# A change to a kernel

A Trainium2 kernel in raw Bass. Each change is traced through the code before it is run; then its result is given, and at the end why.

## The inputs

From the reference program:

~~~python
D_MODEL = 2048
BATCH = 1
SEQ = 256
DEPTH = 2
MIX_WIDTH = D_MODEL
HEAD_DIM = 128
ATTN_WIDTH = MIX_WIDTH // 2
N_HEADS = ATTN_WIDTH // HEAD_DIM
POOL_WIDTH = MIX_WIDTH - ATTN_WIDTH
POOL_WINDOWS = (2, 4, 8, 16)
N_POOL_GROUPS = len(POOL_WINDOWS)
POOL_GROUP = POOL_WIDTH // N_POOL_GROUPS
IN_WIDTH = 3 * ATTN_WIDTH + POOL_WIDTH
DILATED_CONFIGS = ((128, 1), (512, 4), (2048, 16))
Q_BLOCK = 64
ROPE_DIM = HEAD_DIM // 4
ROPE_THETA = 500000.0
D_FF = 4 * D_MODEL
EPS = 1e-6
NEG_BIG = -1e30
kernel_name = "hybrid_dilated_attn_multiscale_pool_encoder"
_drawn_inputs = setup_inputs
def setup_inputs(seed: int = 0) -> dict:
    key = jax.random.key(seed)
    ks = jax.random.split(key, 16)
    f32 = jnp.float32
    def gain(k, n):
        return 1.0 + 0.05 * jax.random.normal(k, (DEPTH, n), f32)
    x = jax.random.normal(ks[0], (BATCH, SEQ, D_MODEL), f32)
    positions = jnp.broadcast_to(jnp.arange(SEQ, dtype=jnp.int32), (BATCH, SEQ))
    return {
        "x": x,
        "positions": positions,
        "g_mix_pre": gain(ks[1], D_MODEL),
        "w_in": jax.random.normal(ks[2], (DEPTH, D_MODEL, IN_WIDTH), f32) * D_MODEL ** -0.5,
        "g_attn_out": gain(ks[3], ATTN_WIDTH),
        "w_pool": jax.random.normal(ks[4], (DEPTH, N_POOL_GROUPS, POOL_GROUP, POOL_GROUP), f32) * POOL_GROUP ** -0.5,
        "pool_scale": 1.0 + 0.1 * jax.random.normal(ks[5], (DEPTH, POOL_WIDTH), f32),
        "g_pool_out": gain(ks[6], POOL_WIDTH),
        "w_out": jax.random.normal(ks[7], (DEPTH, MIX_WIDTH, D_MODEL), f32) * MIX_WIDTH ** -0.5,
        "g_mix_post": gain(ks[8], D_MODEL),
        "g_ffn_pre": gain(ks[9], D_MODEL),
        "w_up": jax.random.normal(ks[10], (DEPTH, D_MODEL, D_FF), f32) * D_MODEL ** -0.5,
        "w_down": jax.random.normal(ks[11], (DEPTH, D_FF, D_MODEL), f32) * D_FF ** -0.5,
        "g_ffn_post": gain(ks[12], D_MODEL),
    }
def setup_inputs(seed=0):
    import zlib
    import numpy as np
    out = dict(_drawn_inputs(seed))
    spreads = {}
    factors = {}
    for name, (base, spread) in spreads.items():
        noise = np.random.default_rng([zlib.crc32(name.encode()), seed]).standard_normal(out[name].shape)
        drawn = base * np.exp(spread * noise) if base else spread * noise
        out[name] = __import__('jax').numpy.asarray(drawn.astype(out[name].dtype))
    for name, factor in factors.items():
        out[name] = (out[name] * factor).astype(out[name].dtype)
    return out
~~~

## The kernel

This version passes the check below. Parts that the changes do not touch are left out, as marked.

~~~python
import numpy as np
import concourse.bass as bass
from concourse import mybir
F32 = mybir.dt.float32
F32R = mybir.dt.float32r
I32 = mybir.dt.int32
ALU = mybir.AluOpType
ACT = mybir.ActivationFunctionType
AX = mybir.AxisListType
P = 128
D = 2048
SEQ = 256
DEPTH = 2
T = SEQ // P
HALF_W = D // 2
HEADS = HALF_W // 128
WINDOWS = (2, 4, 8, 16)
GROUP = HALF_W // len(WINDOWS)
D_FF = 4 * D
ROPE = 32
THETA = 500000.0
EPS = 1e-6
NEG_BIG = -1e30
CH = 512
KT = D // P
PAIRS = 4
FF_GROUPS = D_FF // D
UNITS_A = 8
CHUNKS = D // CH
# ... lines 30 to 33 left out
HU_LAYER = HU_F + FF_GROUPS * HU_GROUP
ACC_B1 = UNITS_A
# ... lines 36 to 65 stand in the diff
T_INIT = 2 * CHUNKS
def trunc_bits(v, bits):
    m, e = np.frexp(v)
    return float(np.ldexp(np.trunc(np.ldexp(m, bits)), int(e) - bits))
def build(nc, x_in, positions, g_mix_pre, w_in, g_attn_out, w_pool, pool_scale, g_pool_out,
# ... lines 71 to 73 left out
        at = top[0]
# ... lines 75 to 77 left out
    def at(name, shape, dtype, offset):
        return nc.alloc_sbuf_tensor_at(name, shape, dtype, offset=offset)
    def own(name, shape, dtype=F32):
        return at(name, shape, dtype, region(4 * int(np.prod(shape[1:]))))
# ... lines 82 to 92 left out
    o_sqsum = at("o_sqsum", [P, 2 * SEQ], F32, r_h + 14336)
    r_f = region(2 * 4 * KT * SEQ)
# ... lines 95 to 112 stand in the diff
    xg = at("xg", [P, XG_SLOTS, CH], F32, r_xg)
# ... lines 114 to 131 stand in the diff
    den = own("den", [P, HEADS, T])
    rden = own("rden", [P, HEADS, T])
    minus_half = own("minus_half", [P, 2])
    minus_one = own("minus_one", [P, 1])
    ones = own("ones", [P, 1])
# ... lines 137 to 141 left out
    acc_pair = [nc.alloc_psum_tensor(f"acc_pair{t}", [P, 2, CH], F32) for t in range(T)]
    acc_bank = [pair[:, 0, :] for pair in acc_pair]
    s_bank = [pair[:, 1, :] for pair in acc_pair]
    t_bank = [nc.alloc_psum_tensor(f"t_bank{n}", [P, CH], F32) for n in range(2)]
    o_bank = nc.alloc_psum_tensor("o_bank", [P, CH], F32)
    ssa_bank = nc.alloc_psum_tensor("ssa_bank", [P, CH], F32)
    sem = nc.alloc_semaphore
    gains_loaded, others_loaded, pos_loaded = (sem("gains_loaded"), sem("others_loaded"),
                                               sem("pos_loaded"))
# ... lines 151 to 157 stand in the diff
    acc_done = sem("acc_done")
    acc_free = [sem(f"acc_free{t}") for t in range(T)]
    tb_done = [sem(f"tb_done{n}") for n in range(2)]
    tb_free = [sem(f"tb_free{n}") for n in range(2)]
    x_ready, xg_ready = sem("x_ready"), sem("xg_ready")
# ... lines 163 to 177 stand in the diff
    o_done, o_squared, o_summed = sem("o_done"), sem("o_squared"), sem("o_summed")
    ssa_done = sem("ssa_done")
    def h_cols(t):
        return slice(t * P, (t + 1) * P)
    def c_cols(c):
        return slice(c * CH, (c + 1) * CH)
    ld = bass.ds
# ... lines 185 to 190 left out
    def result_stands(eng, t, result, hu):
        if t == 0:
            eng.wait_ge(acc_done, result + 1)
        else:
            eng.wait_ge(w_used, RING + PAIRS * hu + PAIRS)
    with nc.Block() as block:
        @block.sync
        def _(sp):
            x_rows = x_in[0].rearrange("(t p) d -> t p d", p=P)
            sp.dma_start(x[:, 0, 0:D // 2], x_rows[0][:, 0:D // 2]).then_inc(x_loaded[0], 16)
            def load_half(w, l, row, col, hu):
                for p in range(PAIRS):
                    sp.wait_ge(lo_made, hu * PAIRS + p + 1)
                    src = w[ld(l, 1), ld(row + p * 2 * P, 2 * P), ld(col, CH)]
                    sp.dma_start(raw[:, p, :].rearrange("p (k c) -> p k c", k=2),
                                 src.rearrange("a (k p) c -> p (a k) c", p=P)
                                 ).then_inc(raw_loaded[p], 16)
            def load_unit(w, l, row, col, hu):
                load_half(w, l, row, col, hu)
                load_half(w, l, row + HALF_W, col, hu + 1)
            def load_post_row(g, l):
                src = g[ld(l, 1), :].to_broadcast([P, D])
                sp.dma_start(post_row[:, :], src).then_inc(post_row_loaded, 16)
            def load_group(l, g):
                hu = l * HU_LAYER + HU_F + g * HU_GROUP
                with sp.Fori(0, CHUNKS) as u:
# ... lines 217 to 226 stand in the diff
                row += n
            sp.dma_start(pos_i[:, :], positions[0].rearrange("(t p) -> p t", p=P),
                         allow_slow_non_contiguous=True).then_inc(pos_loaded, 16)
# ... lines 230 to 245 stand in the diff
                with sp.Fori(0, CHUNKS) as c:
                    load_half(w_out, l, HALF_W, c * CH, hu + HU_B1 + c)
# ... lines 248 to 251 left out
                sp.wait_ge(post_ready, T_INIT + l * 4 * CHUNKS + 2 * CHUNKS)
# ... lines 253 to 255 left out
            for t in range(T):
                for c in range(CHUNKS):
                    sp.wait_ge(x_ready, 16 * DEPTH + t * CHUNKS + c + 1)
# ... lines 259 to 261 left out
        def _(pe):
# ... lines 263 to 337 left out
            pe.sem_inc(w_used, RING)
            for n in range(2):
                pe.sem_inc(acc_free[n], 1)
            pe.wait_ge(ident_made, 2)
            pe.wait_ge(gains_loaded, 16)
            pe.transpose(s_bank[0][:, 0:2 * KT], rows_mix[:, :], ident[0:2 * KT, 0:2 * KT]
# ... lines 344 to 351 stand in the diff
                a0 = l * ACC_LAYER
                xg0 = XG_SLOTS + l * XG_LAYER
                h_before = h_first_unit(l, 0)
                def first_before(n, p):
# ... lines 356 to 358 left out
                    if (n, p) == (1, 3):
                        if l < 1:
# ... lines 361 to 404 stand in the diff
                    for e in range(2):
# ... lines 406 to 413 stand in the diff
                                    t_bank[e][:, n * SEQ + t * P:n * SEQ + (t + 1) * P],
                                    proj[:, first_unit + h // 4, t, h_cols(h % 4)], ident[:, :])
                        tr.then_inc(tb_done[e], 1)
                def scores(c):
# ... lines 418 to 424 stand in the diff
                            mm = pe.matmul(s_bank[e][:, t * SEQ:(t + 1) * SEQ],
                                           qk_t[:, e, h_cols(t)], qk_t[:, e, SEQ:2 * SEQ],
                                           start=True, stop=True)
                        mm.then_inc(s_done, 1)
# ... lines 429 to 438 left out
                def mix_values(c):
                    if c == 0:
                        for t in range(T):
                            pe.wait_ge(acc_free[t], a0 + 8 + 1)
                    else:
                        pe.wait_ge(xg_ready, l * XG_LAYER + XG_O + c)
                        pe.wait_ge(o_squared, l * 4 + c)
                    for e in range(2):
                        h = 2 * c + e
                        pe.wait_ge(tb_free[e], l * 8 + 2 * c + 2)
                        for kt in range(T):
                            mm = pe.matmul(o_bank[:, e * SEQ:(e + 1) * SEQ],
                                           proj[:, 6 + h // 4, kt, h_cols(h % 4)],
                                           probs_t[:, e, kt, :], start=kt == 0, stop=kt == 1)
# ... lines 453 to 487 stand in the diff
                            pair(t, p, hu0 + HU_B1 + c, c % 2, f_hi, f_lo, 8, acc_bank[t],
                                 True, True, a0 + ACC_B1 + c)
# ... lines 490 to 561 left out
        def _(act):
            def split_hi(hu, half, which=range(PAIRS)):
                for p in which:
                    act.wait_ge(raw_loaded[p], hu * 16 + 16)
                    act.wait_ge(w_used, hu * PAIRS + p + 1)
                    act.copy(w_hi[:, half * PAIRS + p, :], raw[:, p, :]).then_inc(hi_made, 1)
# ... lines 568 to 573 left out
            def stationary_hi(i, dst, slot, k):
                act.wait_ge(xg_ready, i + 1)
                act.copy(dst, xg[:, slot, :].rearrange("p (k n) -> p k n", k=k)).then_inc(st_hi, 1)
# ... lines 577 to 582 left out
            def h_squares(l, h, t):
                for c in range(CHUNKS):
                    i = t * CHUNKS + c
                    act.wait_ge(x_ready, l * 16 + 8 * h + i + 1)
                    if h or i:
                        act.wait_ge(sq_done, l * SQ_LAYER + (0, SQ_H2)[h] + i)
                    act.activation(junk[:, :], x[:, t, c_cols(c)], ACT.Square,
                                   accum_out=ss_x[:, t, c:c + 1]).then_inc(sq_done, 1)
# ... lines 591 to 595 left out
            def take_proj(l, u, t):
                act.wait_ge(rstd_ready, T + l * RS_LAYER + RS_X1 + t + 1)
                result_stands(act, t, l * ACC_LAYER + u, l * HU_LAYER + u * 2 + 1)
                act.mul(proj_out(u, t), acc_bank[t][:, :], rstd[:, COL_X1 + t:COL_X1 + t + 1]
# ... lines 600 to 606 stand in the diff
                          ).then_inc(gains_loaded, 16)
            act.dma_start(x[:, 0, D // 2:], x_rows[0][:, D // 2:]).then_inc(x_loaded[1], 16)
            act.wait_ge(ones_made, 1)
            act.copy(warm[:, :], ones[:, :]).then_inc(warm_done, 1)
            act.wait_ge(gain_ready, 1)
# ... lines 612 to 618 left out
            for l in range(DEPTH):
                hu0 = l * HU_LAYER
                a0 = l * ACC_LAYER
                xg0 = l * XG_LAYER
                h_first_unit(l, 0, hu0)
                take_proj(l, 0, 0)
# ... lines 625 to 631 stand in the diff
                    take_proj(l, u, 1)
                if l < 1:
                    act.wait_ge(angle_ready, 1)
                    act.activation(sin_t[:, :, :], rt[0][:, :, :], ACT.Sin
# ... lines 636 to 661 stand in the diff
                        act.copy(qk_t[:, e, :], t_bank[e][:, :]).then_inc(tb_free[e], 1)
# ... lines 663 to 747 left out
                def turned_unit(g, u, hu):
                    turned_hi(g, u, 0)
                    split_hi(hu + 2, 0)
                    split_hi(hu + 3, 1)
                    turned_hi(g, u, 1)
# ... lines 753 to 794 left out
        def _(dve):
            def split_lo(hu, half, which=range(PAIRS)):
                for p in which:
                    dve.wait_ge(hi_made, hu * PAIRS + p + 1)
                    slot = half * PAIRS + p
                    dve.tensor_tensor(w_lo[:, slot, :], raw[:, p, :],
                                      w_hi[:, slot, :].bitcast(F32), ALU.subtract
                                      ).then_inc(lo_made, 1)
            def scaled(i, slot, bank, g, k):
                dve.wait_ge(st_lo, i + 1)
                dve.tensor_tensor(
                    xg[:, slot, :].rearrange("p (k n) -> p k n", k=k),
                    bank[:, :].rearrange("p (k n) -> p k n", k=k),
                    gain[:, g:g + k, None].to_broadcast([P, k, CH // k]), ALU.mult
                    ).then_inc(xg_ready, 1)
            def mean(col, src):
                dve.tensor_scalar(src, src, 1.0 / D, EPS, ALU.mult, ALU.add,
                                  accum_out=mean_sq[:, col:col + 1]).then_inc(mean_ready, 1)
            def add_posts(l, h, which):
                for i in which:
# ... lines 815 to 823 stand in the diff
                for i in which:
                    t, c = i // CHUNKS, i % CHUNKS
                    g = (G_MIX, G_FFN)[h] + 4 * c
                    for n in range(2):
                        dve.wait_ge(h_hi_made, h_pair(l, h, i) + 2)
                        for j in (2 * n, 2 * n + 1):
                            lo = dve.scalar_tensor_tensor(
# ... lines 831 to 834 left out
                        lo.then_inc(h_lo_made, 1)
# ... lines 836 to 859 left out
            dve.wait_ge(gain_ready, 1)
            dve.wait_ge(x_loaded[1], 16)
            dve.sem_inc(x_ready, 2)
# ... lines 863 to 871 left out
            dve.sem_inc(x_ready, 4)
# ... lines 873 to 890 stand in the diff
                a0 = l * ACC_LAYER
                xg0 = l * XG_LAYER
                if l > 0:
                    h_first_unit(l, 0, hu0)
# ... lines 895 to 905 stand in the diff
                    qk = proj[:, 2:6, t, :].rearrange("p u (h d) -> p u h d", d=P)
# ... lines 907 to 912 left out
                    for n, (a, b) in enumerate(((x1, cs), (x2, sn), (x2, cs), (x1, sn))):
                        dve.tensor_tensor(rope_tmp[:, n], a, b, ALU.mult).then_inc(rope_step, 1)
                    dve.wait_ge(rope_step, step + 4)
                    dve.tensor_tensor(x1, rope_tmp[:, 0], rope_tmp[:, 1], ALU.subtract
                                      ).then_inc(rope_step, 1)
# ... lines 918 to 947 stand in the diff
                        dve.wait_ge(s_done, l * HEADS + h + 1)
                        if c > 0:
                            dve.wait_ge(tb_done[e], l * TB_LAYER + TB_QK + 2 * c)
                        dve.scalar_tensor_tensor(
                            probs[:, e].rearrange("p t n -> p (t n)"), s_bank[e][:, :],
                            float(P) ** -0.5, bias[:, :, :].rearrange("p t n -> p (t n)"),
                            ALU.mult, ALU.add).then_inc(score_ready, 1)
# ... lines 955 to 1055 left out
                def group(g, first, last):
                    hu = hu0 + HU_F + g * HU_GROUP
                    def turned_unit(u):
                        turned_square(g, u, 0)
                        split_lo(hu + u * 2 + 2, 0, (0,))
                        turned_lo(g, u, 0)
                        split_lo(hu + u * 2 + 2, 0, (1, 2, 3))
                        split_lo(hu + u * 2 + 3, 1, (0, 1, 2))
                        turned_square(g, u, 1)
                        split_lo(hu + u * 2 + 3, 1, (3,))
                        turned_lo(g, u, 1)
# ... lines 1067 to 1075 left out
                    if first:
                        dve.wait_ge(rstd_ready, T + l * RS_LAYER + RS_X2 + T)
# ... lines 1078 to 1081 left out
                        down_sum(g, c, 1, first)
                    if not last:
# ... lines 1084 to 1090 stand in the diff
                    down_sum(g, c, 0, first)
                    mean_post(SQ_F, ff_order(0, c), COL_POST2, 0)
                    add_posts(l + 1, 0, range(4))
                    if l < DEPTH - 1:
                        dve.wait_ge(gain_ready, 4 + 2 * l + 2)
# ... lines 1096 to 1101 stand in the diff
                        split_lo(hu + HU_GROUP + 1, 1, (0,))
                    mean_post(SQ_F, ff_order(1, c), COL_POST2, 1)
# ... lines 1104 to 1113 left out
        def _(pool):
            def stationary_lo(i, hi, lo, slot, k):
                pool.wait_ge(st_hi, i + 1)
                pool.tensor_tensor(lo, xg[:, slot, :].rearrange("p (k n) -> p k n", k=k),
                                   hi.bitcast(F32), ALU.subtract).then_inc(st_lo, 1)
# ... lines 1119 to 1126 left out
            def post_gain(l, h, t, c):
                pool.wait_ge(sq_done, l * SQ_LAYER + (SQ_F, SQ_B2)[h]
                             + (ff_order, mix_order)[h](t, c) + 1)
                part = acc[:, t, c_cols(c)]
                pool.tensor_tensor(part, part, post_row[:, c_cols(c)], ALU.mult
                                   ).then_inc(post_ready, 1)
# ... lines 1133 to 1143 left out
            def step(ins):
                steps[0] += 1
                ins.then_inc(table_step, 1)
                pool.wait_ge(table_step, steps[0])
# ... lines 1148 to 1196 left out
            def bias_table():
# ... lines 1198 to 1214 left out
                for n in (2, 3):
                    step(pool.tensor_scalar(m, c, float(n), float(np.log(n)), ALU.is_equal,
# ... lines 1217 to 1256 stand in the diff
                                  f_lo[:, 2 * c:2 * c + 2, :], c % 2, 2)
                root(l, RS_A, COL_A, 2)
# ... lines 1259 to 1268 left out
                for c in range(CHUNKS - 1):
                    for t in range(T):
                        post_gain(l, 0, t, c)
# ... lines 1272 to 1278 stand in the diff
    import concourse.bacc as bacc
# ... lines 1280 to 1291 left out
~~~

## The check

Each version is built for the chip and then run in the instruction-level simulator with its race detector on. The run must end, and the outputs must be finite and agree with the reference within bounds. A version can fail by a data race, a semaphore race, a deadlock, NaN or inf, wrong values, a read of memory that it has not written, or a refusal by the build. The simulator fills memory that was never written with NaN and refuses most reads of bytes that still belong to an earlier tile.

## Change 1, to the kernel above

~~~diff
--- before.py
+++ after.py
@@ -36,30 +36,25 @@
 ACC_B2 = ACC_B1 + CHUNKS
 ACC_F = ACC_B2 + CHUNKS
 ACC_LAYER = ACC_F + FF_GROUPS * 2 * CHUNKS
-TB_Y = 4
-TB_QK = 6
-TB_H2 = 14
-TB_F = 18
+TB_QK = 4
+TB_H2 = 12
+TB_F = 16
 TB_LAYER = TB_F + 1
-XG_Y = 0
-XG_O = 4
-XG_LAYER = 8
-SQ_Y = 8
-SQ_B2 = 10
-SQ_H2 = 18
-SQ_F = 26
-SQ_LAYER = 34
+XG_O = 0
+XG_LAYER = 4
+SQ_B2 = 8
+SQ_H2 = 16
+SQ_F = 24
+SQ_LAYER = 32
 RS_X1, RS_P, RS_A, RS_POST1, RS_X2, RS_POST2 = 0, 2, 3, 4, 6, 8
 RS_LAYER = 10
 COL_X1, COL_P, COL_A, COL_POST1, COL_X2, COL_POST2 = 0, 2, 4, 6, 8, 10
-G_MIX, G_FFN, G_ATTN, G_POOL, G_LAYER = 0, 16, 32, 40, 48
-Y_ORDER = [(0, 0), (1, 0), (0, 1), (1, 1)]
+G_MIX, G_FFN, G_ATTN, G_POOL, G_SCALE, G_LAYER = 0, 16, 32, 40, 48, 56
 def mix_order(t, c):
     return 4 * (c // 2) + 2 * t + c % 2
 def ff_order(t, c):
     return 2 * c + t
-BAND = P + max(WINDOWS) // 2
-BAND_AT = SEQ - BAND
+EDGE = max(WINDOWS) // 2
 RING = 2 * PAIRS
 RAW = PAIRS
 XG_SLOTS = 2
@@ -95,18 +90,22 @@
     f_hi = at("f_hi", [P, KT, SEQ], F32R, r_f)
     f_lo = at("f_lo", [P, KT, SEQ], F32R, r_f + 4 * KT * SEQ)
     w_pool_s = at("w_pool_s", [P, len(WINDOWS) * 2, GROUP], F32, r_f)
-    scale_row = at("scale_row", [P, HALF_W], F32, r_f + 4 * KT * SEQ)
+    r_u = r_f + 4 * 8 * SEQ
+    wide_row = SEQ + 2 * EDGE
+    u_sum = [at(f"u_sum{n}", [P, 2, wide_row], F32, r_u + 8 * wide_row * n) for n in range(2)]
+    rstd_row = at("rstd_row", [P, SEQ], F32, r_u + 16 * wide_row)
+    u_t = at("u_t", [P, 8, wide_row], F32, r_u + 16 * wide_row + 4 * SEQ)
+    y_sq = at("y_sq", [P, 2, 2 * SEQ], F32, r_f + 4 * KT * SEQ)
+    y_sum = at("y_sum", [P, 2 * SEQ], F32, r_f + 4 * KT * SEQ + 16 * SEQ)
     r_acc = region(4 * T * D)
     acc = at("acc", [P, T, D], F32, r_acc)
     pooled_t = at("pooled_t", [P, 2 * len(WINDOWS), SEQ], F32, r_acc)
-    tmp_i = at("tmp_i", [P, T, SEQ], I32, r_acc)
-    tmp = [at(f"tmp{n}", [P, T, SEQ], F32, r_acc + 2048 * (n + 1)) for n in range(3)]
+    tmp_i = at("tmp_i", [P, T, SEQ], I32, r_acc + 4 * D)
+    tmp = [at(f"tmp{n}", [P, T, SEQ], F32, r_acc + 4 * D + 2048 * (n + 1)) for n in range(3)]
     r_qkv = region(4 * 6 * T * CH)
     assert r_qkv == r_acc + 4 * T * D
     proj = at("proj", [P, UNITS_A, T, CH], F32, r_acc + 4 * D)
-    y = at("y", [P, 2, T, CH], F32, r_acc + 4 * D)
     junk = at("junk", [P, CH], F32, r_qkv + 4 * T * CH)
-    junk_y = at("junk_y", [P, 2, CH], F32, r_acc)
     act_f = at("act_f", [P, T, CH], F32, r_qkv)
     post_row = own("post_row", [P, D])
     r_xg = region(4 * XG_SLOTS * CH)
@@ -114,18 +113,17 @@
     rope_tmp = at("rope_tmp", [P, 4, 4, 4, ROPE // 2], F32, r_xg)
     ident = own("ident", [P, P])
     bias = own("bias", [P, T, SEQ])
-    band = own("band", [P, len(WINDOWS), T, BAND])
+    over_count = own("over_count", [P, len(WINDOWS), SEQ])
     rows_mix = at("rows_mix", [2 * KT, P], F32, r_f)
-    rows_others = at("rows_others", [4 * KT, P], F32, r_f + 4 * P)
+    rows_others = at("rows_others", [5 * KT, P], F32, r_f + 4 * P)
     gains_d = own("gains_d", [P, 2, DEPTH + 1, KT])
-    gains_half = own("gains_half", [P, 2, DEPTH + 1, KT // 2])
+    gains_half = own("gains_half", [P, 3, DEPTH + 1, KT // 2])
     gain = own("gain", [P, G_LAYER])
     cos_t = own("cos_t", [P, T, ROPE // 2])
     sin_t = own("sin_t", [P, T, ROPE // 2])
     pos_i = own("pos_i", [P, T], I32)
     ss_x = own("ss_x", [P, T, CHUNKS])
     ss_post = own("ss_post", [P, T, CHUNKS])
-    ss_p = own("ss_p", [P, T])
     mean_sq = own("mean_sq", [P, 12])
     rstd = own("rstd", [P, 12])
     neg_max = own("neg_max", [P, HEADS, T])
@@ -151,7 +149,7 @@
     ones_made, warm_done = sem("ones_made"), sem("warm_done")
     x_loaded = [sem(f"x_loaded{n}") for n in range(3)]
     raw_loaded = [sem(f"raw_loaded{p}") for p in range(RAW)]
-    pool_w_loaded, scale_loaded = sem("pool_w_loaded"), sem("scale_loaded")
+    pool_w_loaded = sem("pool_w_loaded")
     post_row_loaded = sem("post_row_loaded")
     stored = sem("stored")
     hi_made, lo_made, w_used = sem("hi_made"), sem("lo_made"), sem("w_used")
@@ -163,15 +161,17 @@
     st_hi, st_lo = sem("st_hi"), sem("st_lo")
     h_hi_made, h_lo_made = sem("h_hi_made"), sem("h_lo_made")
     sq_done, mean_ready, rstd_ready = sem("sq_done"), sem("mean_ready"), sem("rstd_ready")
-    post_ready = sem("post_ready")
+    post_ready, last_ready = sem("post_ready"), sem("last_ready")
     f_ready, fhi_made, flo_made = sem("f_ready"), sem("fhi_made"), sem("flo_made")
     setup_done, gains_turned, gains_ready, gain_ready = (sem("setup_done"), sem("gains_turned"),
                                                          sem("gains_ready"), sem("gain_ready"))
-    ident_made, table_step, band_ready, bias_ready = (sem("ident_made"), sem("table_step"),
-                                                      sem("band_ready"), sem("bias_ready"))
+    ident_made, table_step, count_ready, bias_ready = (sem("ident_made"), sem("table_step"),
+                                                      sem("count_ready"), sem("bias_ready"))
     angle_ready, rope_table_ready = sem("angle_ready"), sem("rope_table_ready")
-    pooled_done, pooled_ready, y_done, y_ready = (sem("pooled_done"), sem("pooled_ready"),
-                                                  sem("y_done"), sem("y_ready"))
+    row_done, row_ready = sem("row_done"), sem("row_ready")
+    u_step, pooled_ready, y_done = sem("u_step"), sem("pooled_ready"), sem("y_done")
+    y_squared, y_hi_made, y_lo_made = sem("y_squared"), sem("y_hi_made"), sem("y_lo_made")
+    y_summed, ssy_done = sem("y_summed"), sem("ssy_done")
     rope_step = sem("rope_step")
     s_done, score_ready, max_ready = sem("s_done"), sem("score_ready"), sem("max_ready")
     exp_done, rden_ready, prob_ready = sem("exp_done"), sem("rden_ready"), sem("prob_ready")
@@ -217,10 +217,10 @@
                     load_unit(w_up, l, 0, g * D + u * CH, hu + u * 2)
                 with sp.Fori(0, CHUNKS) as c:
                     load_unit(w_down, l, g * D, c * CH, hu + 2 * CHUNKS + c * 2)
-            load_half(w_in, 0, 0, 3 * HALF_W, 0)
+            load_half(w_in, 0, 0, 0, 0)
             sp.dma_start(x[:, 1, :], x_rows[1]).then_inc(x_loaded[2], 16)
             row = 0
-            for g in (g_ffn_pre, g_attn_out, g_pool_out):
+            for g in (g_ffn_pre, g_attn_out, g_pool_out, pool_scale):
                 n = DEPTH * g.shape[1] // P
                 sp.dma_start(rows_others[row:row + n, :], g.rearrange("l (k p) -> (l k) p", p=P)
                              ).then_inc(others_loaded, 16)
@@ -230,16 +230,15 @@
             for l in range(DEPTH):
                 hu = l * HU_LAYER
                 if l > 0:
-                    load_half(w_in, l, 0, 3 * HALF_W, hu)
-                load_half(w_in, l, HALF_W, 3 * HALF_W, hu + 1)
-                load_unit(w_in, l, 0, 3 * HALF_W + CH, hu + 2)
+                    load_half(w_in, l, 0, 0, hu)
+                load_half(w_in, l, HALF_W, 0, hu + 1)
+                load_unit(w_in, l, 0, 3 * HALF_W, hu + 2)
                 sp.wait_ge(acc_done, l * ACC_LAYER + 1)
                 sp.dma_start(w_pool_s[:, :, :],
                              w_pool[ld(l, 1)].rearrange("a g (c p) d -> p (a g c) d", p=P)
                              ).then_inc(pool_w_loaded, 16)
-                sp.dma_start(scale_row[:, :], pool_scale[ld(l, 1), :].to_broadcast([P, HALF_W])
-                             ).then_inc(scale_loaded, 16)
-                with sp.Fori(0, 6) as u:
+                load_unit(w_in, l, 0, 3 * HALF_W + CH, hu + 4)
+                with sp.Fori(1, 6) as u:
                     load_unit(w_in, l, 0, u * CH, hu + 4 + u * 2)
                 sp.wait_ge(post_ready, T_INIT + l * 4 * CHUNKS)
                 load_post_row(g_mix_post, l)
@@ -344,8 +343,8 @@
                          ).then_inc(gains_turned, 1)
             h_turns(0, 0, (0, 1))
             def others_turn():
-                pe.wait_ge(others_loaded, 16 * 3)
-                pe.transpose(s_bank[1][:, 0:4 * KT], rows_others[:, :], ident[0:4 * KT, 0:4 * KT]
+                pe.wait_ge(others_loaded, 16 * 4)
+                pe.transpose(s_bank[1][:, 0:5 * KT], rows_others[:, :], ident[0:5 * KT, 0:5 * KT]
                              ).then_inc(gains_turned, 1)
             for l in range(DEPTH):
                 hu0 = l * HU_LAYER
@@ -361,44 +360,36 @@
                             others_turn()
                     h_before(n, p)
                 unit(hu0, a0, h_hi, h_lo, first_before)
-                with pe.Fori(1, 6) as u:
+                def spread_rstd(n, p):
+                    if (n, p) == (0, 2):
+                        pe.wait_ge(rstd_ready, T + l * RS_LAYER + RS_X1 + T)
+                        for t in range(T):
+                            mm = pe.matmul(o_bank[:, h_cols(t)],
+                                           rstd[:, COL_X1 + t:COL_X1 + t + 1].to_broadcast([P, P]),
+                                           ident[:, :], start=True, stop=True)
+                        mm.then_inc(row_done, 1)
+                turned_unit(hu0 + 2, a0 + 1)
+                turned_unit(hu0 + 4, a0 + 2, spread_rstd)
+                with pe.Fori(3, 6) as u:
                     unit(hu0 + u * 2, a0 + u, h_hi, h_lo)
-                def pooled(g):
+                def pool_out(g):
+                    pe.wait_ge(pooled_ready, l * 4 + 4)
                     if g >= 2:
-                        pe.wait_ge(pooled_ready, l * 4 + g - 1)
-                    for ct in range(2):
-                        ch = g * GROUP + ct * P
-                        src = [proj[:, ch // CH, t, ch % CH:ch % CH + P] for t in range(T)]
-                        dst = s_bank[g % 2]
-                        o = ct * SEQ
-                        pe.matmul(dst[:, o:o + BAND], src[0], band[:, g, 0, :],
-                                  start=True, stop=False)
-                        pe.matmul(dst[:, o + BAND_AT:o + BAND], src[1],
-                                  band[:, g, 1, 0:BAND - BAND_AT], start=False, stop=True)
-                        mm = pe.matmul(dst[:, o + BAND:o + SEQ], src[1],
-                                       band[:, g, 1, BAND - BAND_AT:BAND], start=True, stop=True)
-                    mm.then_inc(pooled_done, 1)
-                def pool_out(g):
-                    pe.wait_ge(pooled_ready, l * 4 + g + 1)
-                    if g < 2:
-                        pe.wait_ge(pooled_ready, l * 4 + g + 3)
-                    else:
-                        pe.wait_ge(y_ready, l * 4 + g - 1)
+                        pe.wait_ge(y_lo_made, l * 4 + g - 1)
+                    for m in range(2):
+                        for ct in range(2):
+                            mm = pe.matmul(s_bank[g % 2][:, m * SEQ:(m + 1) * SEQ],
+                                           w_pool_s[:, 2 * g + ct, m * P:(m + 1) * P],
+                                           pooled_t[:, 2 * g + ct, :], start=ct == 0, stop=ct == 1)
+                    mm.then_inc(y_done, 1)
+                def sum_y():
+                    pe.wait_ge(y_summed, l * 4 + 4)
                     for t in range(T):
-                        for ct in range(2):
-                            mm = pe.matmul(s_bank[g % 2][:, t * GROUP:(t + 1) * GROUP],
-                                           pooled_t[:, 2 * g + ct, h_cols(t)],
-                                           w_pool_s[:, 2 * g + ct, :], start=ct == 0, stop=ct == 1)
-                    mm.then_inc(y_done, 1)
-                def y_turn(i):
-                    t, c = Y_ORDER[i]
-                    pe.wait_ge(y_ready, l * 4 + 2 * c + 2)
-                    if i >= 2:
-                        pe.wait_ge(xg_ready, l * XG_LAYER + XG_Y + i - 1)
-                    for j in range(4):
-                        tr = pe.transpose(t_bank[i % 2][:, h_cols(j)],
-                                          y[:, c, t, h_cols(j)], ident[:, :])
-                    tr.then_inc(tb_done[i % 2], 1)
+                        for m in range(2):
+                            mm = pe.matmul(ssa_bank[:, T + t:T + t + 1],
+                                           y_sum[:, m * SEQ + t * P:m * SEQ + (t + 1) * P],
+                                           ones[:, :], start=m == 0, stop=m == 1)
+                    mm.then_inc(ssy_done, 1)
                 def turn_qk(c):
                     if c == 0:
                         pe.wait_ge(rope_step, l * 12 + 12)
@@ -406,8 +397,6 @@
                         h = 2 * c + e
                         if c > 0:
                             pe.wait_ge(tb_free[e], l * 8 + 2 * c)
-                        else:
-                            pe.wait_ge(xg_ready, l * XG_LAYER + XG_Y + 3 + e)
                         for n, first_unit in enumerate((2, 4)):
                             for t in range(T):
                                 tr = pe.transpose(
@@ -418,7 +407,7 @@
                     for e in range(2):
                         pe.wait_ge(tb_free[e], l * 8 + 2 * c + 1)
                         if c == 0:
-                            pe.wait_ge(y_ready, l * 4 + 3 + e)
+                            pe.wait_ge(y_lo_made, l * 4 + 3 + e)
                         else:
                             pe.wait_ge(score_ready, l * HEADS + 2 * c + e - 1)
                         for t in range(T):
@@ -453,35 +442,22 @@
                     mm.then_inc(o_done, 1)
                 def with_v0(n, p):
                     if (n, p) == (0, 2):
-                        for t in range(T):
-                            pe.wait_ge(acc_free[t], a0 + 2 + 1)
-                        pe.wait_ge(band_ready, 1)
-                        pooled(0)
-                        pooled(1)
-                    if (n, p) == (1, 2):
-                        pooled(2)
-                        pooled(3)
-                    if (n, p) == (2, 2):
                         pe.wait_ge(pool_w_loaded, l * 16 + 16)
                         pool_out(0)
                         pool_out(1)
-                    if (n, p) == (3, 2):
+                    if (n, p) == (2, 2):
                         pool_out(2)
                         pool_out(3)
                 def with_v1(n, p):
-                    if (n, p) == (0, 2):
-                        y_turn(0)
-                        y_turn(1)
                     if (n, p) == (1, 2):
-                        y_turn(2)
-                        y_turn(3)
+                        sum_y()
                     if (n, p) == (2, 2):
                         turn_qk(0)
                     if (n, p) == (3, 0):
                         scores(0)
                 unit(hu0 + 12, a0 + 6, h_hi, h_lo, with_v0)
                 unit(hu0 + 14, a0 + 7, h_hi, h_lo, with_v1)
-                pe.wait_ge(st_lo, xg0 + XG_O)
+                pe.wait_ge(y_lo_made, l * 4 + 4)
                 for c in range(CHUNKS):
                     for t in range(T):
                         for p in range(PAIRS):
@@ -600,7 +576,7 @@
                         ).then_inc(acc_free[t], 1)
             def proj_out(u, t):
                 if isinstance(u, int):
-                    return proj[:, u, t, :]
+                    return proj[:, max(u, 2), t, :]
                 return proj[:, ld(u, 1), t, :].rearrange("p a c -> p (a c)")
             x_rows = x_in[0].rearrange("(t p) d -> t p d", p=P)
             act.dma_start(rows_mix[:, :], g_mix_pre.rearrange("l (k p) -> (l k) p", p=P)
@@ -625,7 +601,13 @@
                 split_hi(hu0 + 2, 0)
                 split_hi(hu0 + 3, 1)
                 take_proj(l, 0, 1)
-                with act.Fori(1, 6) as u:
+                split_hi(hu0 + 4, 0)
+                split_hi(hu0 + 5, 1)
+                act.wait_ge(row_done, l + 1)
+                act.copy(rstd_row[:, :], o_bank[:, 0:SEQ]).then_inc(row_ready, 1)
+                split_hi(hu0 + 6, 0)
+                split_hi(hu0 + 7, 1)
+                with act.Fori(3, 6) as u:
                     take_proj(l, u, 0)
                     split_hi(hu0 + u * 2 + 2, 0)
                     split_hi(hu0 + u * 2 + 3, 1)
@@ -636,26 +618,29 @@
                                    ).then_inc(rope_table_ready, 1)
                     act.activation(cos_t[:, :, :], rt[1][:, :, :], ACT.Sin
                                    ).then_inc(rope_table_ready, 1)
-                def take_pooled(g):
-                    act.wait_ge(pooled_done, l * 4 + g + 1)
-                    act.copy(pooled_t[:, 2 * g:2 * g + 2, :],
-                             s_bank[g % 2][:, :].rearrange("p (c n) -> p c n", c=2)
-                             ).then_inc(pooled_ready, 1)
-                for g in range(4):
-                    take_pooled(g)
+                def y_parts(g):
+                    act.wait_ge(y_done, l * 4 + g + 1)
+                    if g >= 2:
+                        act.wait_ge(y_summed, l * 4 + g - 1)
+                    for m in range(2):
+                        col = G_SCALE + 2 * g + m
+                        sq = act.activation(y_sq[:, g % 2, m * SEQ:(m + 1) * SEQ],
+                                            s_bank[g % 2][:, m * SEQ:(m + 1) * SEQ], ACT.Square,
+                                            scale=gain[:, col:col + 1])
+                    sq.then_inc(y_squared, 1)
+                    for m in range(2):
+                        col = G_POOL + 2 * g + m
+                        hi = act.mul(f_hi[:, 8 + 2 * g + m, :],
+                                     s_bank[g % 2][:, m * SEQ:(m + 1) * SEQ], gain[:, col:col + 1])
+                    hi.then_inc(y_hi_made, 1)
+                y_parts(0)
+                y_parts(1)
                 take_proj(l, 6, 0)
                 split_hi(hu0 + 14, 0)
+                y_parts(2)
+                y_parts(3)
                 split_hi(hu0 + 15, 1)
                 take_proj(l, 6, 1)
-                act.wait_ge(y_ready, l * 4 + 4)
-                for t in range(T):
-                    act.wait_ge(sq_done, l * SQ_LAYER + SQ_Y + t)
-                    act.activation(junk_y[:, :, :], y[:, :, t, :], ACT.Square,
-                                   accum_out=ss_p[:, t:t + 1]).then_inc(sq_done, 1)
-                for i in range(4):
-                    t, c = Y_ORDER[i]
-                    stationary_hi(xg0 + XG_Y + i,
-                                  f_hi[:, 8 + 4 * c:12 + 4 * c, h_cols(t)], i % 2, 4)
                 def take_qk(c):
                     for e in range(2):
                         act.wait_ge(tb_done[e], l * TB_LAYER + TB_QK + 2 * c + 1)
@@ -815,9 +800,15 @@
                     t, c = i // CHUNKS, i % CHUNKS
                     col = (COL_POST2, COL_POST1)[h] + t
                     dve.wait_ge(rstd_ready, l * RS_LAYER + h * (RS_POST1 + T) + t + 1)
-                    dve.wait_ge(post_ready, l * 4 * CHUNKS + h * (2 * CHUNKS)
-                                + (ff_order, mix_order)[h](t, c) + 1)
-                    dve.scalar_tensor_tensor(x[:, t, c_cols(c)], acc[:, t, c_cols(c)],
+                    if (l, h, i) == (DEPTH, 0, 2 * CHUNKS - 1):
+                        dve.wait_ge(last_ready, 1)
+                    else:
+                        dve.wait_ge(post_ready, l * 4 * CHUNKS + h * (2 * CHUNKS)
+                                    + (ff_order, mix_order)[h](t, c) + 1)
+                    part = acc[:, t, c_cols(c)]
+                    if (l, h, i) == (DEPTH, 0, 2 * CHUNKS - 1):
+                        part = act_f[:, 0, :]
+                    dve.scalar_tensor_tensor(x[:, t, c_cols(c)], part,
                                              rstd[:, col:col + 1], x[:, t, c_cols(c)],
                                              ALU.mult, ALU.add).then_inc(x_ready, 1)
             def h_chunks(l, h, which):
@@ -873,18 +864,23 @@
             h_first_unit(0, 0, 0, False)
             dve.wait_ge(gains_turned, 2)
             half = KT // 2
-            for at_col, n, src in ((G_FFN, KT, 0), (G_ATTN, half, 2 * KT), (G_POOL, half, 3 * KT)):
+            for at_col, n, src in ((G_FFN, KT, 0), (G_ATTN, half, 2 * KT)):
                 dve.tensor_copy(gain[:, at_col:at_col + n], s_bank[1][:, src:src + n]
                                 ).then_inc(gain_ready, 1)
             dve.tensor_copy(gains_d[:, 1, 0:DEPTH, :],
                             s_bank[1][:, 0:2 * KT].rearrange("p (l k) -> p l k", l=DEPTH)
                             ).then_inc(gains_ready, 1)
-            for n in range(2):
-                src = s_bank[1][:, (2 + n) * KT:(3 + n) * KT]
-                dve.tensor_copy(gains_half[:, n, 0:DEPTH, :],
-                                src.rearrange("p (l k) -> p l k", l=DEPTH)).then_inc(gains_ready, 1)
+            def half_rows(n):
+                return s_bank[1][:, (2 + n) * KT:(3 + n) * KT].rearrange("p (l k) -> p l k", l=DEPTH)
+            for n in (0, 2):
+                dve.tensor_copy(gains_half[:, n, 0:DEPTH, :], half_rows(n)).then_inc(gains_ready, 1)
+            dve.wait_ge(gains_ready, 4)
+            dve.tensor_tensor(gains_half[:, 1, 0:DEPTH, :], half_rows(1),
+                              gains_half[:, 2, 0:DEPTH, :], ALU.mult).then_inc(gains_ready, 1)
+            dve.wait_ge(gains_ready, 5)
+            dve.tensor_copy(gain[:, G_POOL:G_LAYER].rearrange("p (y k) -> p y k", y=2),
+                            gains_half[:, 1:3, 0, :]).then_inc(gain_ready, 1)
             dve.wait_ge(gain_ready, 4)
-            dve.wait_ge(gains_ready, 4)
             dve.wait_ge(setup_done, 3)
             for l in range(DEPTH):
                 hu0 = l * HU_LAYER
@@ -895,11 +891,54 @@
                 split_lo(hu0 + 2, 0)
                 mean_x(l, 0, 1)
                 split_lo(hu0 + 3, 1)
-                with dve.Fori(1, 6) as u:
-                    split_lo(hu0 + u * 2 + 2, 0)
-                    split_lo(hu0 + u * 2 + 3, 1)
+                steps = [l * 20]
+                def u_do(ins):
+                    steps[0] += 1
+                    ins.then_inc(u_step, 1)
+                    dve.wait_ge(u_step, steps[0])
+                def turned_u(pos, b):
+                    g = 2 * (pos - 1) + b
+                    result_stands(dve, b, a0 + pos, hu0 + 2 * pos + 1)
+                    dve.tensor_reduce(u_t[:, 2 * g:2 * g + 2, EDGE:EDGE + SEQ],
+                                      acc_pair[b][:, :, :].rearrange("p k (s n) -> p k n s", s=2),
+                                      AX.X, ALU.add).then_inc(acc_free[b], 1)
+                def pool_rows(g):
+                    u = u_t[:, 2 * g:2 * g + 2, :]
+                    inner = u[:, :, EDGE:EDGE + SEQ]
+                    dve.wait_ge(acc_free[g % 2], 1 + a0 + 1 + g // 2 + 1)
+                    dve.wait_ge(row_ready, l + 1)
+                    u_do(dve.tensor_tensor(inner, inner,
+                                           rstd_row[:, None, :].to_broadcast([P, 2, SEQ]), ALU.mult))
+                    lo, hi, now = 0, wide_row, u
+                    for n in range(g + 1):
+                        near, far = ((1, 0), (1, 1), (2, 2), (4, 4))[n]
+                        lo, hi = lo + near, hi - far
+                        nxt = u_sum[n % 2]
+                        u_do(dve.tensor_tensor(nxt[:, :, lo:hi], now[:, :, lo - near:hi - near],
+                                               now[:, :, lo + far:hi + far], ALU.add))
+                        now = nxt
+                    part = pooled_t[:, 2 * g:2 * g + 2, :]
+                    u_do(dve.tensor_tensor(part, now[:, :, EDGE:EDGE + SEQ],
+                                           over_count[:, g, None, :].to_broadcast([P, 2, SEQ]),
+                                           ALU.mult))
+                    dve.tensor_tensor(part, part, inner, ALU.subtract).then_inc(pooled_ready, 1)
+                u_do(dve.memset(u_t[:, :, 0:EDGE], 0.0))
+                u_do(dve.memset(u_t[:, :, EDGE + SEQ:], 0.0))
+                for pos in (1, 2):
+                    turned_u(pos, 0)
+                    split_lo(hu0 + pos * 2 + 2, 0)
+                    split_lo(hu0 + pos * 2 + 3, 1, (0, 1, 2))
+                    turned_u(pos, 1)
+                    split_lo(hu0 + pos * 2 + 3, 1, (3,))
+                if l < 1:
+                    dve.wait_ge(count_ready, 1)
+                for pos, which in ((3, (0, 1)), (4, (2,)), (5, (3,))):
+                    for g in which:
+                        pool_rows(g)
+                    split_lo(hu0 + pos * 2 + 2, 0)
+                    split_lo(hu0 + pos * 2 + 3, 1)
                 dve.wait_ge(rope_table_ready, 2)
-                dve.wait_ge(st_lo, xg0 + XG_Y + XG_SLOTS)
+                dve.wait_ge(st_lo, xg0 + XG_O + XG_SLOTS)
                 hr = ROPE // 2
                 for t in range(T):
                     dve.wait_ge(acc_free[t], 1 + a0 + 6)
@@ -918,30 +957,30 @@
                     dve.tensor_tensor(x2, rope_tmp[:, 2], rope_tmp[:, 3], ALU.add
                                       ).then_inc(rope_step, 1)
                 dve.wait_ge(rope_step, l * 12 + 12)
-                def scale_pooled(g):
-                    dve.wait_ge(y_done, l * 4 + g + 1)
-                    row = scale_row[:, g * GROUP:(g + 1) * GROUP]
-                    dve.tensor_tensor(y[:, g // 2, :, (g % 2) * GROUP:(g % 2 + 1) * GROUP],
-                                      s_bank[g % 2][:, :].rearrange("p (t n) -> p t n", t=T),
-                                      row[:, None, :].to_broadcast([P, T, GROUP]), ALU.mult
-                                      ).then_inc(y_ready, 1)
-                dve.wait_ge(scale_loaded, l * 16 + 16)
-                split_lo(hu0 + 14, 0, (0, 1))
-                scale_pooled(0)
-                scale_pooled(1)
-                split_lo(hu0 + 14, 0, (2, 3))
-                split_lo(hu0 + 15, 1, (0, 1))
-                scale_pooled(2)
-                scale_pooled(3)
-                split_lo(hu0 + 15, 1, (2, 3))
-                for i in range(4):
-                    t, c = Y_ORDER[i]
-                    dve.wait_ge(tb_done[i % 2], l * TB_LAYER + TB_Y + i // 2 + 1)
-                    scaled(xg0 + XG_Y + i, i % 2, t_bank[i % 2], G_POOL + 4 * c, 4)
-                for t in range(T):
-                    dve.wait_ge(sq_done, l * SQ_LAYER + SQ_Y + t + 1)
-                dve.tensor_scalar(mean_sq[:, COL_P:COL_P + 2], ss_p[:, :], 1.0 / HALF_W, EPS,
-                                  ALU.mult, ALU.add).then_inc(mean_ready, 1)
+                def y_rest(g):
+                    dve.wait_ge(y_hi_made, l * 4 + g + 1)
+                    for m in range(2):
+                        col = G_POOL + 2 * g + m
+                        lo = dve.scalar_tensor_tensor(
+                            f_lo[:, 8 + 2 * g + m, :], s_bank[g % 2][:, m * SEQ:(m + 1) * SEQ],
+                            gain[:, col:col + 1], f_hi[:, 8 + 2 * g + m, :].bitcast(F32),
+                            ALU.mult, ALU.subtract)
+                    lo.then_inc(y_lo_made, 1)
+                    if g == 0:
+                        dve.tensor_copy(y_sum[:, :], y_sq[:, 0, :]).then_inc(y_summed, 1)
+                    else:
+                        dve.wait_ge(y_summed, l * 4 + g)
+                        dve.tensor_tensor(y_sum[:, :], y_sum[:, :], y_sq[:, g % 2, :], ALU.add
+                                          ).then_inc(y_summed, 1)
+                y_rest(0)
+                y_rest(1)
+                split_lo(hu0 + 14, 0)
+                y_rest(2)
+                y_rest(3)
+                split_lo(hu0 + 15, 1)
+                dve.wait_ge(ssy_done, l + 1)
+                dve.tensor_scalar(mean_sq[:, COL_P:COL_P + 2], ssa_bank[:, T:2 * T],
+                                  1.0 / HALF_W, EPS, ALU.mult, ALU.add).then_inc(mean_ready, 1)
                 def masked_scores(c):
                     for e in range(2):
                         h = 2 * c + e
@@ -1084,7 +1123,7 @@
                         return
                     c = CHUNKS - 1
                     for src, at_col in ((gains_d, G_MIX), (gains_half, G_ATTN)):
-                        n = 2 * src.shape[3]
+                        n = src.shape[1] * src.shape[3]
                         dve.tensor_copy(gain[:, at_col:at_col + n],
                                         src[:, :, ld(l + 1, 1), :].rearrange("p y a k -> p (y a) k")
                                         ).then_inc(gain_ready, 1)
@@ -1096,6 +1135,10 @@
                         h_chunks(l + 1, 0, (0, 1))
                         split_lo(hu + HU_GROUP, 0, (0, 1))
                     down_sum(g, c, 1, first)
+                    if l == DEPTH - 1:
+                        dve.wait_ge(acc_free[1], 1 + a0 + ACC_F + g * 8 + CHUNKS + c + 1)
+                        dve.tensor_tensor(act_f[:, 0, :], acc[:, 1, c_cols(c)],
+                                          post_row[:, c_cols(c)], ALU.mult).then_inc(last_ready, 1)
                     if l < DEPTH - 1:
                         split_lo(hu + HU_GROUP, 0, (2, 3))
                         h_chunks(l + 1, 0, (2,))
@@ -1217,40 +1260,24 @@
                                             ALU.mult))
                     step(pool.tensor_tensor(b, b, m, ALU.add))
                 pool.sem_inc(bias_ready, 1)
-            def band_table():
-                eye = tmp[0][:, :, 0:BAND]
-                row = tmp[1][:, 0, :]
-                step(pool.memset(eye, 0.0))
-                step(pool.affine_select(eye, eye, [[BAND_AT - P, T], [1, BAND]], ALU.not_equal, 1.0,
-                                        base=0, channel_multiplier=-1))
+            def count_rows():
                 for n, w in enumerate(WINDOWS):
                     h = w // 2
+                    row = over_count[:, n, :]
                     step(pool.memset(row, 1.0 / w))
                     for i in range(h):
                         step(pool.memset(row[:, i:i + 1], 1.0 / (i + h)))
                     for i in range(SEQ - h + 1, SEQ):
                         step(pool.memset(row[:, i:i + 1], 1.0 / (SEQ - i + h)))
-                    for jt in range(T):
-                        b = band[:, n, jt, :]
-                        at_i = jt * (BAND_AT - P)
-                        step(pool.affine_select(b, row[:, jt * BAND_AT:jt * BAND_AT + BAND],
-                                                [[-1, BAND]], ALU.is_ge, 0.0, base=h - at_i,
-                                                channel_multiplier=1))
-                        step(pool.affine_select(b, b, [[1, BAND]], ALU.is_ge, 0.0,
-                                                base=at_i + h - 1, channel_multiplier=-1))
-                        step(pool.tensor_tensor(b, b, eye[:, jt, :], ALU.subtract))
-                pool.sem_inc(band_ready, 1)
+                pool.sem_inc(count_ready, 1)
             for l in range(DEPTH):
                 xg0 = l * XG_LAYER
+                if l < 1:
+                    count_rows()
                 h_first_unit(l, 0)
                 if l < 1:
                     rope_tables()
                     bias_table()
-                    band_table()
-                for i in range(4):
-                    t, c = Y_ORDER[i]
-                    stationary_lo(xg0 + XG_Y + i, f_hi[:, 8 + 4 * c:12 + 4 * c, h_cols(t)],
-                                  f_lo[:, 8 + 4 * c:12 + 4 * c, h_cols(t)], i % 2, 4)
                 root(l, RS_P, COL_P, 2)
                 for c in range(CHUNKS):
                     stationary_lo(xg0 + XG_O + c, f_hi[:, 2 * c:2 * c + 2, :],
@@ -1272,7 +1299,8 @@
                 root(l, RS_POST2, COL_POST2)
                 post_gain(l, 0, 0, CHUNKS - 1)
                 root(l, RS_POST2 + 1, COL_POST2 + 1)
-                post_gain(l, 0, 1, CHUNKS - 1)
+                if l < DEPTH - 1:
+                    post_gain(l, 0, 1, CHUNKS - 1)
 _INS = ("x", "positions", "g_mix_pre", "w_in", "g_attn_out", "w_pool", "pool_scale", "g_pool_out",
         "w_out", "g_mix_post", "g_ffn_pre", "w_up", "w_down", "g_ffn_post")
 def kernel(**inputs):
~~~

### Trace

1. The diff, in order.
 - Constants: TB, XG, SQ renumbered; `G_SCALE` added; `G_LAYER` 56; band replaced by `EDGE` = 8.
 - Buffers: `u_sum`, `rstd_row`, `u_t`, `y_sq`, `y_sum` inside `r_f`; `tmp*` moved up 8192 bytes in `r_acc`; `y`, `junk_y`, `scale_row`, `ss_p` gone; `over_count`, a wider `rows_others`, `gains_half` and `gain`.
 - Semaphores: `row_*`, `u_step`, `y_*`, `ssy_done`, `last_ready`, `count_ready`.
 - SP: new unit order, and `pool_scale` joins the gain rows.
 - PE: two turned units, `spread_rstd`, turned `pool_out`, `sum_y`; `pooled` and `y_turn` removed.
 - ACT: `max(u, 2)`, the row copy, `y_parts`.
 - DVE: the last post product, gain products, `turned_u`, `pool_rows`, `y_rest`, the mean from `ssa_bank`.
 - Pool: `count_rows` instead of the band, no y stationaries, the last `post_gain` dropped.

2. `r_f` spans 32768 bytes. `w_pool_s` is 0..8192. `u_sum` is 8192..12544, `rstd_row` 12544..13568, and `u_t` 13568..22272 (8*272*4 = 8704). `y_sq` is 16384..20480 and `y_sum` 20480..22528. `f_hi[8:]` is 8192..16384 and `f_lo[8:]` 24576..32768. So `y_sq`, `y_sum` and `f_hi[8:]` overwrite the u buffers. Can ACT write while DVE still reads `u_t`? `y_parts` waits for `y_done`, and `pool_out` first does `pe.wait_ge(pooled_ready, l * 4 + 4)`, incremented by the last reader of `inner` in group 3. Closed. `f_lo[0:2]` over `y_sq` comes only after o_bank results, which PE issues behind `sum_y`.

3. Layer 1: does `dve.memset(u_t...)` hit `f_hi`/`f_lo` still being read by layer 0's down projection? It follows `split_lo(hu0 + 2, 0)`, whose `hi_made` needs `w_used >= (hu0+2)*4+p+1`. With the initial 8, that is a pair of unit hu0 used by PE. The Trainium skill (TensorE) states that matmuls complete in program order, so the old reads are over.

4. Unit order. Position 0 is column 0 (q, first half), positions 1 and 2 are u, and positions 3..7 are columns CH..5*CH at `hu + 4 + u * 2` for u = 1..5, i.e. hu+6..hu+14. Position 0 stores to `proj[:, max(0, 2)]`; positions 3, 4, 5 store to units 3, 4, 5; v goes to 6 and 7. `turn_qk` reads 2..3 and 4..5, matching. ACT splits 2,3,4,5,6,7 and then u=3 gives 8,9, u=5 gives 12,13. DVE gives pos 1: 4,5; pos 2: 6,7; pos 3: 8,9; pos 5: 12,13. No half is skipped.

5. `tmp_i` and `tmp` fill `r_acc`+8192..16384, proj units 0 and 1, now unwritten. `pooled_t` uses 0..8192. For layer 1, DVE's own `add_posts` read that half of acc before h was made, and `mean_x` stands behind their results. No collision.

6. `turned_u` drains both banks of `acc_pair[b]`; PE writes s_bank there. Was `s_bank[1]` still holding gains in layer 0? Position 0's `take_proj(l, 0, 1)` waits for rstd, which needs `mean_x`, issued by DVE after the gain copies; a position 1 write gated by `acc_free[1]` is therefore late enough. The body of `turned_unit` is left out; its callback signature and the (s n) column order cannot be checked. The DVE split order around it resembles the FFN one: three pairs of the second half, then b = 1, then pair 3.
 `pool_rows` waits `1 + a0 + 1 + g // 2 + 1`: g=0 gives a0+3 = initial 1 plus positions 0 and 1; g=3 gives a0+4. Correct. ACT and DVE both increment `acc_free`, but at each change from one to the other the increment needs a result that PE began after the preceding one.

7. `spread_rstd`: the stationary operand is rstd broadcast [k, m], moving ident; out[m, n] = rstd[n]. PE waits for both roots. ACT waits `row_done` before splitting hu0+6, while the unit holding the callback needs only hu0+4 and +5, already split. No cycle. Later `mix_values` writes `o_bank` after `acc_free` a0+9, given by ACT behind its copy.

8. Window sums. n=0 writes [1,272) = u[i-1]+u[i]; n=1 [2,271) = four terms i-2..i+1; n=2 [4,269) = i-4..i+3; n=3 [8,265) = i-8..i+7. The used slice is 8..264, and every slice read lies inside the previous one. Edges are zeroed in each layer. `u_step`: 2 + (3+4+5+6) = 20, equal to `l * 20`. Counts: i<h gives i+h; i>=SEQ-h+1 gives SEQ-i+h, both right. `count_ready` precedes the first read.

9. `pool_out` gives [channel, token] in `s_bank[g % 2]`; the two m groups run in turn, so a start that clears bits hurts no open group. Reuse for g=2 waits `y_lo_made` l*4+1, after ACT and DVE have read group 0. Do ACT and DVE collide on one bank? `y_rest` waits `y_hi_made`, attached to ACT's last read, and the ScalarE queue is FIFO. `y_sq[g % 2]` reuse waits `y_summed` l*4+g-1. `scores(0)` waits counts 3 and 4 for banks 0 and 1.
 Deadlock? PE reaches (2,2) of v0 needing `y_rest(0)` and `(1)`, placed before `split_lo(hu0 + 14, 0)`; ACT's `y_parts(0)`, `(1)` stand before `take_proj(l, 6, 0)`. `sum_y` at (1,2) of v1 needs `y_rest(3)`, and DVE splits hu0+15 before waiting for `ssy_done`. Closed.

10. `sum_y` multiplies y_sum [channel, token] by `ones`: token sums in `ssa_bank` columns 2 and 3. The square uses `G_SCALE` only; f uses pool gain times scale. Both agree with scale, norm, gain. Each `y_rest` operation has one PSUM tensor.

11. Gains: rows 32+16+16+16 = 80 = 5*KT, `others_loaded` 64. `gain_ready` is 1+2+1 = 4. `gains_ready` reaches 4 after ffn and two halves if the mix copy counted one, as the old wait of 4 with three later increments requires; then 5. The product takes one PSUM input. Layer copy: 32+24 = 56.

12. Renumbering: SQ drops the two y squares (34 to 32), XG four items (8 to 4), TB two per bank (19 to 17). `st_lo` for rope is l*4+2, matching the initial two. The removed `xg_ready` wait of `turn_qk(0)` guarded y turns that no longer exist; the earlier h turns were consumed by the end of unit 0.

13. Last post product: DVE reads `post_row` with no load wait. But `add_posts(l + 1, 0, range(4))` before it waits `post_ready` from Pool's product on that row. The read of `acc` waits `acc_free[1]` at ACC_F+g*8+4+c+2 over a0, the down result. `act_f` is idle by then, and `junk` lies 4096 bytes above. `last_ready` orders the readback.

14. Space: band's 4352 bytes leave and 4096 come, plus 128 for the gains. No growth.

15. No fault is found. The riskiest access is ACT writing `y_sq` and `f_hi[8:]` over `u_t`, closed by `pe.wait_ge(pooled_ready, l * 4 + 4)`. The remaining doubt is the unseen body of `turned_unit`. The forecast is a pass.

Verdict before the run: it passes the check (chance of passing: 82 in 100).

### Result

The version passed the check. It also gave the right result on a Trainium2 chip.

## Why change 1 passed

A near version deadlocked:

~~~text
DeadlockException: Deadlock detected!
simulate(): machine quiescent with 12 timeline(s) still parked — deadlock:
  Core 0: DVE waits for an instruction of its own.
  The program has branches, so an instruction said to be still to come may never run.
  Core 0: DVE is stuck at I-11392 (Memset, kernel.py:926): u_step (Sem151) is 21 and must be >= 25. DVE I-11392 (Memset, kernel.py:926) would add 1, but DVE is stuck at it; 18 more instructions would add to it.
  Core 0: ACT is stuck at I-9063 (EventSemaphore, just before kernel.py:543): raw_loaded0 (Sem108) is 1488 and must be >= 1504. SP I-768 (DMACopy, kernel.py:205) would add 16, but SP is stuck at it; 12 more instructions would add to it.
[cut]
~~~

From that version to this one:

~~~diff
--- before.py
+++ after.py
@@ -892,5 +892,5 @@
                 mean_x(l, 0, 1)
                 split_lo(hu0 + 3, 1)
-                steps = [l * 24]
+                steps = [l * 20]
                 def u_do(ins):
                     steps[0] += 1
~~~

`u_do` compares the running semaphore `u_step` with a Python count that restarts in each layer from `steps = [l * 20]`. The code decides the rule: the base must equal the increments of one layer. Those are two memsets, and for each group one `rstd_row` multiply, `g + 1` window adds and one `over_count` multiply. That gives 2 + 3 + 4 + 5 + 6 = 20. The final subtract increments `pooled_ready`, so it does not count.

The near version had `l * 24`. Layer 0 starts from 0 and is unaffected. In layer 1 the first memset brings `u_step` to 21, while the wait after it asks for 25. The message shows exactly this: DVE is stuck at a Memset, `u_step` "is 21 and must be >= 25". That Memset and the "18 more instructions" are the other 19 of layer 1's 20 increments, and all stand behind the wait. The ACT wait on `raw_loaded0` is likely a consequence, since SP's loads wait for `lo_made` from the stopped DVE.

The overlay of `y_sq`, `y_sum` and `f_hi[8:]` on `u_t` is held by `pe.wait_ge(pooled_ready, l * 4 + 4)` before the first `pool_out`. No run shows a version without that wait.

The trace in hindsight. The forecast was right. Step 8 decided the point that the near version tests: "2 + (3+4+5+6) = 20, equal to `l * 20`", which recounts correctly. Recounted against the code, one sentence is too wide: step 10 says that each `y_rest` operation has one PSUM tensor, but only the `scalar_tensor_tensor` reads `s_bank`, while the copy and the add on `y_sum` have none. Its point, at most one PSUM input per operation, holds. The byte ranges of step 2, the window limits of step 8, the 80 gain rows and 56 gain columns of step 11, and the 4352, 4096 and 128 bytes of step 14 all hold. Steps 6 and 15 left open the unprinted body of `turned_unit` and its (s n) column order; the passing result settles both. Step 11 inferred the first `gains_ready` increment from the old wait, and the result agrees.

To carry over. When a change adds a per-layer step counter over a semaphore that is never reset, count the increments of one whole layer, inner loops included, and compare the total with the base used for the next layer. Layer 0 starts from zero and cannot expose a wrong base.
